# Latent-attention mixer: query-head factors and latent sums moved into spare PSUM columns, with rescheduled key/value scale and weight-split steps

A Trainium2 kernel in raw Bass, reviewed for correctness before it was run.

## The reference

~~~python
import math
import jax, jax.numpy as jnp
from jax import lax
import numpy as np
D_MODEL = 1024
BATCH = 1
SEQ = 512
DEPTH = 2
CHUNK = 64
N_MIXERS = 3
Q_BLOCK = 128
EPS = 1e-6
ROPE_THETA = 10000.0
NEG = -1e30
H_A = 16
DH_A = 64
H_IDX = 8
D_IDX = 64
D_IDX_ROPE = 32
TOPK_MAX = 256
T5_BUCKETS = 32
T5_MAX_DIST = 128
A_IN = 3 * H_A * DH_A + H_IDX * D_IDX + D_IDX + H_IDX
H_B = 16
Q_LORA = 256
KV_LORA = 128
QK_NOPE = 64
QK_ROPE = 32
V_DIM = 64
B_DOWN = Q_LORA + KV_LORA + QK_ROPE
H_C = 16
DH_C = 64
LEFT_CHUNKS = 8
REL_MAX_PAST = 128
REL_SPAN = REL_MAX_PAST + CHUNK
D_FF = 2816
CONV_W = 3
N_A = (DEPTH + 2) // N_MIXERS
N_B = (DEPTH + 1) // N_MIXERS
N_C = DEPTH // N_MIXERS
kernel_name = 'hybrid_chunk_causal_dsa_mla_band_convffn'
def rms_norm(x, g):
    xf = x.astype(jnp.float32)
    y = xf * lax.rsqrt(jnp.mean(xf * xf, axis=-1, keepdims=True) + EPS)
    return (y * g.astype(jnp.float32)).astype(x.dtype)
def rope_tables(seq, dim, dtype):
    inv = 1.0 / (ROPE_THETA ** (jnp.arange(0, dim, 2, dtype=jnp.float32) / dim))
    ang = jnp.arange(seq, dtype=jnp.float32)[:, None] * inv[None, :]
    return jnp.cos(ang).astype(dtype), jnp.sin(ang).astype(dtype)
def rope_tail(x, n_rot, cos, sin):
    xp, xr = x[..., :-n_rot], x[..., -n_rot:]
    x1, x2 = jnp.split(xr, 2, axis=-1)
    rot = jnp.concatenate([x1 * cos - x2 * sin, x1 * sin + x2 * cos], axis=-1)
    return jnp.concatenate([xp, rot], axis=-1)
def t5_bucket(rel):
    nb = T5_BUCKETS // 2
    max_exact = nb // 2
    n = jnp.abs(rel)
    large = max_exact + (jnp.log(jnp.maximum(n, 1).astype(jnp.float32) / max_exact)
                         / math.log(T5_MAX_DIST / max_exact) * (nb - max_exact)).astype(jnp.int32)
    large = jnp.minimum(large, nb - 1)
    return jnp.where(rel > 0, nb, 0) + jnp.where(n < max_exact, n, large)
def chunk_limit(pos):
    return (pos // CHUNK + 1) * CHUNK
def mixer_a(h, w_in, q_g, k_g, kidx_g, w_out, t5_bias):
    B, S, _ = h.shape
    topk = min(TOPK_MAX, S // 4)
    hd = H_A * DH_A
    q, k, v, qi, ki, wi = jnp.split(
        h @ w_in, [hd, 2 * hd, 3 * hd, 3 * hd + H_IDX * D_IDX, 3 * hd + H_IDX * D_IDX + D_IDX], axis=-1)
    q = rms_norm(q.reshape(B, S, H_A, DH_A), q_g)
    k = rms_norm(k.reshape(B, S, H_A, DH_A), k_g)
    v = v.reshape(B, S, H_A, DH_A)
    cos, sin = rope_tables(S, D_IDX_ROPE, h.dtype)
    qi = rope_tail(qi.reshape(B, S, H_IDX, D_IDX), D_IDX_ROPE, cos[:, None, :], sin[:, None, :])
    ki = rope_tail(rms_norm(ki, kidx_g), D_IDX_ROPE, cos, sin)
    pos = jnp.arange(S, dtype=jnp.int32)
    gather = jax.vmap(lambda arr, ib: arr[ib])
    def block(i):
        t0 = i * Q_BLOCK
        qb = lax.dynamic_slice_in_dim(q, t0, Q_BLOCK, axis=1)
        qib = lax.dynamic_slice_in_dim(qi, t0, Q_BLOCK, axis=1)
        wib = lax.dynamic_slice_in_dim(wi, t0, Q_BLOCK, axis=1)
        tq = t0 + jnp.arange(Q_BLOCK, dtype=jnp.int32)
        lim = chunk_limit(tq)
        sc = jnp.einsum('bqhd,bsd->bqhs', qib, ki).astype(jnp.float32) * (D_IDX ** -0.5)
        score = jnp.einsum('bqhs,bqh->bqs', jax.nn.relu(sc), wib.astype(jnp.float32)) * (H_IDX ** -0.5)
        score = jnp.where((pos[None, :] < lim[:, None])[None], score, -jnp.inf)
        _, idx = lax.top_k(score, topk)
        valid = idx < lim[None, :, None]
        ks = gather(k, idx)
        vs = gather(v, idx)
        logits = jnp.einsum('bqhd,bqkhd->bhqk', qb, ks).astype(jnp.float32) * (DH_A ** -0.5)
        bias = t5_bias[t5_bucket(idx - tq[None, :, None])]
        logits = logits + jnp.transpose(bias, (0, 3, 1, 2)).astype(jnp.float32)
        logits = jnp.where(valid[:, None], logits, NEG)
        p = jax.nn.softmax(logits, axis=-1).astype(vs.dtype)
        return jnp.einsum('bhqk,bqkhd->bqhd', p, vs)
    out = lax.map(block, jnp.arange(S // Q_BLOCK))
    out = jnp.transpose(out, (1, 0, 2, 3, 4)).reshape(B, S, hd)
    return out @ w_out
def mixer_b(h, w_down, qa_g, kva_g, w_uq, w_ukv, q_g, k_g, w_out):
    B, S, _ = h.shape
    cq, ckv, kr = jnp.split(h @ w_down, [Q_LORA, Q_LORA + KV_LORA], axis=-1)
    q = (rms_norm(cq, qa_g) @ w_uq).reshape(B, S, H_B, QK_NOPE + QK_ROPE)
    kv = (rms_norm(ckv, kva_g) @ w_ukv).reshape(B, S, H_B, QK_NOPE + V_DIM)
    k_nope, v = kv[..., :QK_NOPE], kv[..., QK_NOPE:]
    k = jnp.concatenate([k_nope, jnp.broadcast_to(kr[:, :, None, :], (B, S, H_B, QK_ROPE))], axis=-1)
    cos, sin = rope_tables(S, QK_ROPE, h.dtype)
    q = rope_tail(rms_norm(q, q_g), QK_ROPE, cos[:, None, :], sin[:, None, :])
    k = rope_tail(rms_norm(k, k_g), QK_ROPE, cos[:, None, :], sin[:, None, :])
    pos = jnp.arange(S, dtype=jnp.int32)
    scale = (QK_NOPE + QK_ROPE) ** -0.5
    def block(i):
        t0 = i * Q_BLOCK
        qb = lax.dynamic_slice_in_dim(q, t0, Q_BLOCK, axis=1)
        lim = chunk_limit(t0 + jnp.arange(Q_BLOCK, dtype=jnp.int32))
        logits = jnp.einsum('bqhd,bshd->bhqs', qb, k).astype(jnp.float32) * scale
        logits = jnp.where((pos[None, :] < lim[:, None])[None, None], logits, NEG)
        p = jax.nn.softmax(logits, axis=-1).astype(v.dtype)
        return jnp.einsum('bhqs,bshd->bqhd', p, v)
    out = lax.map(block, jnp.arange(S // Q_BLOCK))
    out = jnp.transpose(out, (1, 0, 2, 3, 4)).reshape(B, S, H_B * V_DIM)
    return out @ w_out
def mixer_c(h, w_in, q_g, k_g, rel_bias, w_out):
    B, S, _ = h.shape
    q, k, v = jnp.split(h @ w_in, 3, axis=-1)
    q = rms_norm(q.reshape(B, S, H_C, DH_C), q_g)
    k = rms_norm(k.reshape(B, S, H_C, DH_C), k_g)
    v = v.reshape(B, S, H_C, DH_C)
    pad = LEFT_CHUNKS * CHUNK
    band = pad + CHUNK
    kp = jnp.pad(k, ((0, 0), (pad, 0), (0, 0), (0, 0)))
    vp = jnp.pad(v, ((0, 0), (pad, 0), (0, 0), (0, 0)))
    qi = jnp.arange(CHUNK, dtype=jnp.int32)
    kj = jnp.arange(band, dtype=jnp.int32)
    dist = qi[:, None] - kj[None, :] + pad
    bias = rel_bias[:, jnp.clip(dist, -(CHUNK - 1), REL_MAX_PAST) + CHUNK - 1].astype(jnp.float32)
    scale = DH_C ** -0.5
    def chunk(c):
        t0 = c * CHUNK
        qc = lax.dynamic_slice_in_dim(q, t0, CHUNK, axis=1)
        kc = lax.dynamic_slice_in_dim(kp, t0, band, axis=1)
        vc = lax.dynamic_slice_in_dim(vp, t0, band, axis=1)
        key_ok = (t0 - pad + kj) >= 0
        logits = jnp.einsum('bqhd,bkhd->bhqk', qc, kc).astype(jnp.float32) * scale + bias
        logits = jnp.where(key_ok[None, None, None, :], logits, NEG)
        p = jax.nn.softmax(logits, axis=-1).astype(vc.dtype)
        return jnp.einsum('bhqk,bkhd->bqhd', p, vc)
    out = lax.map(chunk, jnp.arange(S // CHUNK))
    out = jnp.transpose(out, (1, 0, 2, 3, 4)).reshape(B, S, H_C * DH_C)
    return out @ w_out
def conv_ffn(h, w_up, conv_w, conv_b, w_down):
    S = h.shape[1]
    u = h @ w_up
    up = jnp.pad(u, ((0, 0), (CONV_W - 1, 0), (0, 0)))
    u = conv_b + sum(conv_w[j] * up[:, j:j + S] for j in range(CONV_W))
    gate, val = jnp.split(u, 2, axis=-1)
    return (jax.nn.silu(gate) * val) @ w_down
def setup_inputs(seed: int = 0) -> dict:
    key = jax.random.key(seed)
    ks = iter(jax.random.split(key, 32))
    f32 = jnp.float32
    def dense(shape, fan_in):
        return jax.random.normal(next(ks), shape, f32) * fan_in ** -0.5
    def gain(shape):
        return 1.0 + 0.05 * jax.random.normal(next(ks), shape, f32)
    def small(shape, s):
        return s * jax.random.normal(next(ks), shape, f32)
    return {
        'x': jax.random.normal(next(ks), (BATCH, SEQ, D_MODEL), f32),
        'norm_mix': gain((DEPTH, D_MODEL)),
        'norm_ffn': gain((DEPTH, D_MODEL)),
        't5_bias': small((T5_BUCKETS, H_A), 0.5),
        'a_w_in': dense((N_A, D_MODEL, A_IN), D_MODEL),
        'a_q_norm': gain((N_A, DH_A)),
        'a_k_norm': gain((N_A, DH_A)),
        'a_kidx_norm': gain((N_A, D_IDX)),
        'a_w_out': dense((N_A, H_A * DH_A, D_MODEL), H_A * DH_A),
        'b_w_down': dense((N_B, D_MODEL, B_DOWN), D_MODEL),
        'b_q_a_norm': gain((N_B, Q_LORA)),
        'b_kv_a_norm': gain((N_B, KV_LORA)),
        'b_w_uq': dense((N_B, Q_LORA, H_B * (QK_NOPE + QK_ROPE)), Q_LORA),
        'b_w_ukv': dense((N_B, KV_LORA, H_B * (QK_NOPE + V_DIM)), KV_LORA),
        'b_q_norm': gain((N_B, QK_NOPE + QK_ROPE)),
        'b_k_norm': gain((N_B, QK_NOPE + QK_ROPE)),
        'b_w_out': dense((N_B, H_B * V_DIM, D_MODEL), H_B * V_DIM),
        'c_w_in': dense((N_C, D_MODEL, 3 * H_C * DH_C), D_MODEL),
        'c_q_norm': gain((N_C, DH_C)),
        'c_k_norm': gain((N_C, DH_C)),
        'c_rel_bias': small((N_C, H_C, REL_SPAN), 0.5),
        'c_w_out': dense((N_C, H_C * DH_C, D_MODEL), H_C * DH_C),
        'f_w_up': dense((DEPTH, D_MODEL, 2 * D_FF), D_MODEL),
        'f_conv_w': dense((DEPTH, CONV_W, 2 * D_FF), CONV_W),
        'f_conv_b': small((DEPTH, 2 * D_FF), 0.01),
        'f_w_down': dense((DEPTH, D_FF, D_MODEL), D_FF),
    }
def reference(x, norm_mix, norm_ffn, t5_bias,
              a_w_in, a_q_norm, a_k_norm, a_kidx_norm, a_w_out,
              b_w_down, b_q_a_norm, b_kv_a_norm, b_w_uq, b_w_ukv, b_q_norm, b_k_norm, b_w_out,
              c_w_in, c_q_norm, c_k_norm, c_rel_bias, c_w_out,
              f_w_up, f_conv_w, f_conv_b, f_w_down):
    for layer in range(DEPTH):
        h = rms_norm(x, norm_mix[layer])
        kind = layer % N_MIXERS
        j = layer // N_MIXERS
        if kind == 0:
            m = mixer_a(h, a_w_in[j], a_q_norm[j], a_k_norm[j], a_kidx_norm[j], a_w_out[j], t5_bias)
        elif kind == 1:
            m = mixer_b(h, b_w_down[j], b_q_a_norm[j], b_kv_a_norm[j], b_w_uq[j], b_w_ukv[j],
                        b_q_norm[j], b_k_norm[j], b_w_out[j])
        else:
            m = mixer_c(h, c_w_in[j], c_q_norm[j], c_k_norm[j], c_rel_bias[j], c_w_out[j])
        x = x + m
        x = x + conv_ffn(rms_norm(x, norm_ffn[layer]), f_w_up[layer], f_conv_w[layer],
                         f_conv_b[layer], f_w_down[layer])
    return x
_drawn_inputs = setup_inputs
def setup_inputs(seed=0):
    import zlib
    import numpy as np
    out = dict(_drawn_inputs(seed))
    spreads = {}
    factors = {'a_q_norm': 5.39,
     'a_k_norm': 5.29,
     'b_q_a_norm': 8.0,
     'b_kv_a_norm': 5.328,
     'b_q_norm': 8.0,
     'b_k_norm': 8.0,
     'f_conv_b': 5.37}
    for name, (base, spread) in spreads.items():
        noise = np.random.default_rng([zlib.crc32(name.encode()), seed]).standard_normal(out[name].shape)
        drawn = base * np.exp(spread * noise) if base else spread * noise
        out[name] = __import__('jax').numpy.asarray(drawn.astype(out[name].dtype))
    for name, factor in factors.items():
        out[name] = (out[name] * factor).astype(out[name].dtype)
    return out
~~~

## The kernel before

This version passed the check below.

Parts that the change does not touch are left out, as marked.

~~~python
from contextlib import ExitStack
import numpy as np
import concourse.bass as bass
from concourse import mybir
F32 = mybir.dt.float32
F32R = mybir.dt.float32r
BF16 = mybir.dt.bfloat16
ALU = mybir.AluOpType
ACT = mybir.ActivationFunctionType
AX = mybir.AxisListType.X
P = 128
S = 512
D = 1024
KD = D // P
T = S // P
CHUNK = 64
EPS = 1e-6
NEG = -1e30
SCORE_OUT = -3.0e38
SCORE_TAKEN = -3.3e38
SCORE_CUT = -3.2e38
BIG = 3.0e38
H = 16
DH = 64
PAIRS = H // 2
H_IDX = 8
D_IDX = 64
ROT = 32
HALF = ROT // 2
TOPK = min(256, S // 4)
A_QI = 3 * D
A_KI = A_QI + H_IDX * D_IDX
A_SMALL = D_IDX + H_IDX
A_IN = A_KI + A_SMALL
AWAKE = 12
Q_LORA = 256
KV_LORA = 128
B_DOWN = Q_LORA + KV_LORA + ROT
DB = DH + ROT
QW = H * DB
SPLIT_FROM = 2
FF = 2816
FT = FF // P
CT = 2 * FT
UP_STEPS = FT // 2
SLOT = 2048
BLOCK_N = [128 * (b + 1) for b in range(T)]
ROW = sum(BLOCK_N)
UNITS = 3 * PAIRS
HALVES = 4 * T
Q_HALVES = 2 * T
SHARED_FROM = Q_HALVES - 2
HH = H // 2
U_PARTS = (((1, 0, 256), (0, 256, 128)), ((2, 0, 384),), ((3, 0, 512),))
U_COLS = (384, 384, 512)
G_COL_AT = 96
U_MASK = (0, 384, 768)
MASK_AT = {1: 0, 0: 256, 2: 384, 3: 768}
MIX_AT = (((1, 0), (1, 1), (0, 0)), ((2, 0), (2, 1), (2, 2)), ((3, 0), (3, 1), (3, 2), (3, 3)))
V_KIDX = 36 + 4 * 2 * CT
V_LAT = V_KIDX + D_IDX + 2 * ROT
V_COLS = V_LAT + Q_LORA + KV_LORA
C_COLS = P + 2 * T * HALF
SUMS_BANK = (4, 0, 7, 0)
SUMS_AT = (0, 0, 3 * P, 0)
AHEAD = 5
EARLY = (4, 2)
G_MIX, G_FFN = 0, 16
G_AQ, G_AK, G_BQ, G_BK = 32, 33, 34, 35
G_COLS = 36
U_A = 0
U_AOUT = U_A + 16
U_UP = [U_AOUT + KD, 0]
U_DOWN = [U_UP[0] + 2 * UP_STEPS, 0]
U_B = U_DOWN[0] + FT
U_BOUT = U_B + 6
U_UP[1] = U_BOUT + KD
U_DOWN[1] = U_UP[1] + 2 * UP_STEPS
U_END = U_DOWN[1] + FT
A_CHUNKS = [(A_KI, A_SMALL, "ki"), (A_QI, 512, "qi"), (0, 512, "q"), (512, 512, "q"),
            (D, 512, "k"), (D + 512, 512, "k"), (2 * D, 512, "v"), (2 * D + 512, 512, "v")]
ROUNDS = TOPK // 8
POOL_LO = (U_A + 6, U_A + 16)
TOPK_BEFORE = {3: 4, 4: 8, 5: 8, 6: 9}
TOPK_AMONG = {3: 4, 4: 5, 5: 5, 6: 5}
QI_FROM = 1
assert sum(TOPK_BEFORE.values()) + sum(TOPK_AMONG.values()) == 3 * ROUNDS
ORDER = {0: tuple(range(KD)), 1: (4, 5, 6, 7, 0, 1, 2, 3), 2: (2, 3, 0, 1, 4, 5, 6, 7),
# ... lines 89 to 93 left out
def unit_words(u):
# ... lines 95 to 102 left out
    if u < U_BOUT:
        return (4 * B_DOWN, 4 * B_DOWN, QW, QW, D, D)[u - U_B]
    if u < U_UP[1]:
        return D
# ... lines 107 to 138 left out
def hybrid_layers_kernel(nc, xt, vectors, t5_bias, a_in_wide, a_in_small, a_w_out, b_w_down, b_w_uq,
                         b_w_ukv, b_w_out, f_up, f_w_down, constants, bucket_of, out):
    bias_rows = nc.dram_tensor("bias_rows", [H, 640], F32, kind="Internal").ap()
    bias_tiles = nc.dram_tensor("bias_tiles", [H, P, S], F32, kind="Internal").ap()
    with ExitStack() as ctx:
        def sb(name, shape, dt=F32, scope=ctx):
            return scope.enter_context(nc.sbuf_tensor(name, shape, dt))
        def sem(name):
            return ctx.enter_context(nc.semaphore(name))
# ... lines 148 to 163 left out
        g_kidx = vec[:, V_KIDX:V_KIDX + D_IDX]
        g_bq = vec[:, V_KIDX + D_IDX:V_KIDX + D_IDX + ROT]
        g_bk = vec[:, V_KIDX + D_IDX + ROT:V_LAT]
        g_lat = vec[:, V_LAT:V_COLS]
        ident = con[:, 0:P]
# ... lines 169 to 174 left out
        std = sb("std", [P, T])
        rstd = sb("rstd", [P, T])
        neg_max = sb("neg_max", [P, 4, 2, 2])
        sums = sb("sums", [P, 4, 2, 2])
        inv_sum = sb("inv_sum", [P, 4, 2, 2])
        hs = sb("hs", [P, 2, H])
        hr = sb("hr", [P, 2, H])
        hf = sb("hf", [P, 2, H])
        small = sb("small", [P, T, 8])
        wi = sb("wi", [P, T, H_IDX])
# ... lines 185 to 221 left out
        ps = ctx.enter_context(nc.psum_tensor("ps", [P, 8, 512], F32))
# ... lines 223 to 230 left out
        corner = sb("corner", [P, S])
        rope = sb("rope", [P, 4, T, ROT])
        g_col = sb("g_col", [P, 4])
        stat = sb("stat", [P, 12, T])
        relu = [a_tmp[:, 1152 + 512 * j:1664 + 512 * j] for j in range(3)]
        a_sq = a_tmp[:, 2688:3200]
        ki_sq = a_tmp[:, 3200:3264]
        ki_feat = a_sq[0:A_SMALL, :]
        ki_raw = act[:, 21, 0:T * A_SMALL].rearrange("p (t n) -> p t n", t=T)
        qi_tmp = a_tmp[:, 3264:3520].rearrange("p (j n) -> p j n", j=2)
        bucket_t5 = act[0:32, 10:12].rearrange("p a n -> p (a n)")
        bucket, t5 = bucket_t5[:, 0:640], bucket_t5[:, 640:640 + H]
        bias_mask = [act[:, 16:19].rearrange("p a n -> p (a n)"), act[:, 19:22].rearrange("p a n -> p (a n)")]
        ki_w = act[:, 8:10].rearrange("p a n -> p (a n)")[:, 0:KD * A_SMALL]
        ki_w_hi = uq_hi[:, 0, 0:KD * A_SMALL]
        ki_w_lo = uq_lo[:, 0, 0:KD * A_SMALL]
        bias_sb = act[0:H, 22:24].rearrange("p a n -> p (a n)")[:, 0:640]
        lat = act[:, 0:4, 0:B_DOWN]
        lat_sq = qT[:, 12:16, :].rearrange("p a n -> p (a n)")[:, 0:T * B_DOWN].rearrange("p (t n) -> p t n", t=T)
        tails = act[:, 5, :].rearrange("p (j h d) -> p j h d", j=2, d=ROT)
        c_lo, c_hi = c_pair[:, :, 0, :], c_pair[:, :, 1, :]
        LAT_AT = (Q_LORA, 0, P)
        q_hi = w_hi[0:DB, :, D:SLOT].rearrange("p a (e n) -> p a e n", e=2)
        k_hi = w_lo[0:DB, :, D:SLOT].rearrange("p a (e n) -> p a e n", e=2)
        sum_q, sum_kv, sum_kr, m_tok2, m_inv, part, q_bias, s_sq, k_bias, s_kv, s_inv, kr_by = \
            (stat[:, j, :] for j in range(12))
        SC_AT = {1: 0, 2: 256, 3: 640}
        w_raw = [sem("w_raw0"), sem("w_raw1")]
        w_in = [sem(f"w_in{k}") for k in range(KD)]
        w_piece_hi, w_piece_lo, ki_w_in = sem("w_piece_hi"), sem("w_piece_lo"), sem("ki_w_in")
        w_hi_upper, w_lo_upper = sem("w_hi_upper"), sem("w_lo_upper")
        w_hi_done = sem("w_hi_done")
        w_lo_done = sem("w_lo_done")
        x_in = [sem(f"x_in{k}") for k in range(KD)]
        v_in = sem("v_in")
        b_in = sem("b_in")
        c_in = sem("c_in")
        zeroed = sem("zeroed")
        rows_mm = sem("rows_mm")
        rows_sb = sem("rows_sb")
        bias_out = sem("bias_out")
        act_seq, dve_seq, pool_seq = sem("act_seq"), sem("dve_seq"), sem("pool_seq")
        out_sem = sem("out_sem")
        x_new = {n: sem(f"x_new{n}") for n in range(1, 5)}
        hi_ok = sem("hi_ok")
        lo_ok = sem("lo_ok")
        sq_ok = sem("sq_ok")
        sq_total = sem("sq_total")
        ss_ok = sem("ss_ok")
        std_ok, rstd_ok = sem("std_ok"), sem("rstd_ok")
# ... lines 281 to 316 left out
        r_done = [sem(f"r_done{n}") for n in range(4)]
        f_done = [sem(f"f_done{n}") for n in range(2)]
        f_in = [sem(f"f_in{n}") for n in range(2)]
        f_t2 = [sem(f"f_t2{n}") for n in range(2)]
        f_t1 = [sem(f"f_t1{n}") for n in range(2)]
        f_t0 = [sem(f"f_t0{n}") for n in range(2)]
        f_silu = [sem(f"f_silu{n}") for n in range(2)]
        f_act = [sem(f"f_act{n}") for n in range(2)]
        pb_half, pb_done = sem("pb_half"), sem("pb_done")
        pb_raw = sem("pb_raw")
        pb_sq = sem("pb_sq")
        pb_krot = sem("pb_krot")
        pb_cT, pb_chi, pb_clo = sem("pb_cT"), sem("pb_chi"), sem("pb_clo")
        kv2_in = sem("kv2_in")
        kv_scaled = sem("kv_scaled")
        q_bias_ok, k_bias_ok = sem("q_bias_ok"), sem("k_bias_ok")
        s_kv_ok, s_inv_ok = sem("s_kv_ok"), sem("s_inv_ok")
        m_mm, m_bank = sem("m_mm"), sem("m_bank")
        m_tail = sem("m_tail")
        m_sq = sem("m_sq")
        m_red = sem("m_red")
        m_root = sem("m_root")
        m_rot = sem("m_rot")
        m_nope = sem("m_nope")
        m_tok = sem("m_tok")
        m_tp = sem("m_tp")
        v_ev = sem("v_ev")
        h_ev_act, h_ev_dve = sem("h_ev_act"), sem("h_ev_dve")
        corner_ok = sem("corner_ok")
        a_out_v = a_w_out[0].rearrange("(k p) n -> k p n", p=P)
        b_out_v = b_w_out[0].rearrange("(k p) n -> k p n", p=P)
        b_uq_v = b_w_uq[0].rearrange("(k p) n -> k p n", p=P)
        down_v = [f_w_down[l].rearrange("(k p) n -> k p n", p=P) for l in range(2)]
        block = ctx.enter_context(nc.Block())
        @block.sync
        def _(sp):
            def load(u, src, dst=None, k=None):
                s = u % 2 if k is None else k
                if not isinstance(u, int) or u >= 2:
                    sp.wait_ge(w_lo_done, u - 1)
                sp.dma_start(dst if dst is not None else raw[:, s, :], src).then_inc(w_raw[s], 16)
            for k in range(KD):
                sp.dma_start(xT[:, k, :], xt[:, k, :]).then_inc(x_in[k], 16)
                if k == 0:
                    sp.dma_start(gain, vectors[:, 0:G_COLS]).then_inc(v_in, 16)
                cols = slice((k % 4) * 512, (k % 4 + 1) * 512)
                sp.dma_start(raw[:, k // 4, cols], a_in_wide[0, k // 4, :, cols]).then_inc(w_in[k], 16)
                if k == 2:
                    sp.dma_start(ki_w.rearrange("p (s n) -> p s n", s=2), a_in_small.rearrange("s p n -> p s n"))\
# ... lines 366 to 406 left out
            load(U_B, b_w_down[0].rearrange("p (a n) -> p a n", a=2),
                 raw[:, 0, :].rearrange("p (a n) -> p a n", a=2)[:, :, 0:2 * B_DOWN])
            load(U_B + 1, b_w_down[1], raw[:, 1, 0:4 * B_DOWN])
            for s in range(2):
                load(U_B + 2 + s, b_uq_v[s], raw[:, s, 0:QW])
# ... lines 412 to 428 left out
        def _(pool):
# ... lines 430 to 448 left out
            def tables_of(t, lead):
                return (cos[:, t, :].unsqueeze(1).to_broadcast([P, lead, HALF]),
                        sin[:, t, :].unsqueeze(1).to_broadcast([P, lead, HALF]))
            pool.wait_ge(v_in, 16)
            pool.wait_ge(c_in, 16 * 2)
            for t in range(T):
                pool.wait_ge(pa_free, t + 1)
                kv = ki_tok[:, t, :].unsqueeze(1)
                rotate(1, kv[:, :, 32:48], kv[:, :, 48:64], *tables_of(t, 1), None)
                pool.tensor_copy(ki_tok[:, t, D_IDX:2 * D_IDX], ki_tok[:, t, 0:D_IDX]).then_inc(ki_rot, 1)
# ... lines 459 to 467 left out
            for j, g in enumerate((g_bq, g_bk)):
                for a in range(2):
                    own = g[:, a * HALF:(a + 1) * HALF].unsqueeze(1).to_broadcast([P, T, HALF])
                    other = g[:, (1 - a) * HALF:(2 - a) * HALF].unsqueeze(1).to_broadcast([P, T, HALF])
                    pool.tensor_tensor(rope[:, 2 * j, :, a * HALF:(a + 1) * HALF], cos, own, ALU.mult)
                    chain.then_wait(pool.tensor_tensor(rope[:, 2 * j + 1, :, a * HALF:(a + 1) * HALF], sin, other,
# ... lines 474 to 510 left out
            def turned(x, j, t, done):
                n = x.shape[1]
                t1, t2 = (rope_tmp[:, a, 0:n * ROT].rearrange("p (h d) -> p h d", d=ROT) for a in range(2))
                by_cos, by_sin = (rope[:, 2 * j + a, t, :].unsqueeze(1).to_broadcast([P, n, ROT]) for a in range(2))
                pool.tensor_tensor(t1, x, by_cos, ALU.mult)
                chain.then_wait(pool.tensor_tensor(
# ... lines 517 to 523 left out
            pool.tensor_scalar(raw[:, 0, 0:D], raw[:, 0, 0:D], g_col[:, 0:1], 1.0, ALU.mult, ALU.mult)\
                .then_inc(kv_scaled, 1)
            def kv_lo(q):
                cols = slice(q * D // 4, (q + 1) * D // 4)
                if q == 0:
# ... lines 529 to 535 left out
            def key_tail(t):
                x = lat[:, t, Q_LORA + KV_LORA:B_DOWN]
                pool.wait_ge(pb_sq, t // 2 + 1)
                turned(x.unsqueeze(1), 1, t, pb_krot)
                pool.wait_ge(pb_krot, t + 1)
                if t == 0:
                    pool.wait_ge(s_inv_ok, 2)
                chain.then_wait(pool.tensor_scalar(x, x, kr_by[:, t:t + 1], 1.0, ALU.mult, ALU.mult))
            def key_tails(w):
                g, half = w // 2, w % 2
                pool.wait_ge(m_nope, w + 1)
                tok = tok96[:, g % 2, half * HH * DB:(half + 1) * HH * DB]
                pool.tensor_tensor(tok.rearrange("p (h d) -> p h d", d=DB)[:, :, DH:DB],
                                   lat[:, g - T, Q_LORA + KV_LORA:B_DOWN].unsqueeze(1).to_broadcast([P, HH, ROT]),
                                   hf[:, w % 2, 0:HH].unsqueeze(2).to_broadcast([P, HH, ROT]), ALU.mult)\
                    .then_inc(m_tok, 1)
            def last_query_tails(w):
                g, half = w // 2, w % 2
                pool.wait_ge(m_nope, w + 1)
                tok = tok96[:, g % 2, half * HH * DB:(half + 1) * HH * DB]
                pool.tensor_tensor(tok.rearrange("p (h d) -> p h d", d=DB)[:, :, DH:DB], tails[:, w % 2],
                                   hf[:, w % 2, 0:HH].unsqueeze(2).to_broadcast([P, HH, ROT]), ALU.mult)\
                    .then_inc(m_tok, 1)
            for w in range(Q_HALVES):
                pool.wait_ge(m_tail, w + 1)
                turned(tails[:, w % 2], 0, w // 2, m_rot)
                pool.wait_ge(m_rot, w + 1)
                if w < 4:
                    kv_lo(w)
            last_query_tails(Q_HALVES - 1)
            for t in range(T):
                key_tail(t)
                for w in (2 * (T + t), 2 * (T + t) + 1):
                    key_tails(w)
            def keys_lo(i, e):
                pool.wait_ge(split_hi, 4 * (i - SPLIT_FROM) + 2 * e + 1)
                pool.tensor_tensor(act_lo[0:DB, 8 + 2 * i + e, :], act[0:DB, 8 + 2 * i + e, :],
                                   k_hi[:, i % 2, e, :].bitcast(F32), ALU.subtract).then_inc(split_k_lo, 1)
            for u in range(UNITS):
                normed(1, u)
                if u and next_split(u - 1):
                    keys_lo(*next_split(u - 1))
        @block.scalar
        def _(sc):
            chain = Chain(sc, act_seq)
            def hi(u, free=None, n=None, k=None):
                s = u % 2 if k is None else k
                n = unit_words(u) if n is None else n
                sc.wait_ge(w_raw[s], 8 * (u - s) - 16)
                if free is not None:
                    sc.wait_ge(*free)
                sc.activation(w_hi[:, s, 0:n], raw[:, s, 0:n], ACT.Copy).then_inc(w_hi_done, 1)
            def features_hi(n, k, gain_at):
                if n == 0:
                    sc.wait_ge(x_in[k], 16)
                else:
                    sc.wait_ge(x_new[n], ORDER[n].index(k) + 1)
                sc.activation(h_hi[:, k, :], xT[:, k, :], ACT.Identity,
                              scale=gain[:, gain_at + k:gain_at + k + 1]).then_inc(hi_ok, 1)
# ... lines 595 to 628 left out
            def square(t, n, c):
# ... lines 630 to 633 left out
                sc.activation(a_sq[:, 0:n], ps[:, t, 0:n], ACT.Square,
                              scale=rstd[:, t:t + 1]).then_inc(pa_sq, 1)
                sqn += 1
                sc.wait_ge(pa_ss, sqn)
                sc.activation(hr[:, 0, 0:8], hs[:, 0, 0:8], ACT.Sqrt, bias=eps[:, 0:1],
                              scale=1.0 / DH).then_inc(pa_root, 1)
            def turned_out(kind, half, t):
# ... lines 641 to 664 left out
            for c, (c0, n, kind) in list(enumerate(A_CHUNKS))[1:]:
# ... lines 666 to 676 left out
                for t in token_tiles(kind):
                    if kind == "qi":
                        sc.wait_ge(pa_done, rows_done(c, t))
                        sc.activation(qi_tok[0][:, t, :], ps[:, t, 0:n], ACT.Identity,
                                      scale=rstd[:, t:t + 1]).then_inc(qi_raw, 1)
                    elif kind in "qk":
                        square(t, n, c)
                        if c == 2 and t == 0:
                            turned_out("ki", 0, 0)
                    else:
                        sc.wait_ge(pa_done, rows_done(c, t))
                        bank = t if c == 6 else 4 + t
                        sc.activation(v[:, t, (c - 6) * 512:(c - 5) * 512], ps[:, bank, :], ACT.Identity,
                                      scale=rstd[:, t:t + 1]).then_inc(v_free, 1)
                        if c == len(A_CHUNKS) - 1 and t < 2:
                            exps(0, 1, t)
# ... lines 693 to 697 left out
                if c == 1:
# ... lines 699 to 702 left out
                    for t in range(T):
                        sc.wait_ge(ki_out, 2)
                        chain.then_wait(sc.activation(ki_sq, ki_raw[:, t, 0:D_IDX], ACT.Square,
                                                      scale=rstd[:, t:t + 1], accum_out=small[:, t, 0:1]))
                        sc.activation(small[:, t, 1:2], small[:, t, 0:1], ACT.Sqrt, bias=eps[:, 0:1],
                                      scale=1.0 / D_IDX).then_inc(ki_root, 1)
# ... lines 709 to 849 left out
            def both_banks(w, c0, c1):
                n = 4 * (DB if w < Q_HALVES else 2 * DH)
                return ps[:, 2 * (w % 2):2 * (w % 2) + 2, 0:n].rearrange("p c (h d) -> p c h d", h=4)[:, :, :, c0:c1]
            def raw_tails(w):
# ... lines 854 to 872 left out
            def values(w):
                t = (w - Q_HALVES) // 2
                sc.activation(v[:, t, (w % 2) * 512:(w % 2 + 1) * 512].rearrange("p (c h d) -> p c h d", c=2, d=DH),
                              both_banks(w, DH, 2 * DH), ACT.Identity, scale=s_inv[:, t:t + 1]).then_inc(v_ev, 1)
            def head_roots(w):
                t = (w // 2) % T
# ... lines 879 to 898 left out
            for w in range(HALVES + 2):
# ... lines 900 to 903 left out
                elif w < HALVES:
                    if w == Q_HALVES:
                        sc.wait_ge(s_inv_ok, 2)
                    values(w)
                if 2 <= w < HALVES and w not in (Q_HALVES, Q_HALVES + 1):
# ... lines 909 to 924 left out
                if w == 6:
                    sc.wait_ge(k_bias_ok, 1)
                    sc.activation(s_kv, s_sq, ACT.Sqrt, scale=1.0 / KV_LORA).then_inc(s_kv_ok, 1)
            exps(1, 1, 0)
            exps(1, 1, 1)
# ... lines 930 to 934 left out
        def _(dve):
# ... lines 936 to 947 left out
            def prepare_lo(n, k, gain_at):
                dve.wait_ge(hi_ok, KD * n + ORDER[n].index(k) + 1)
                dve.scalar_tensor_tensor(h_lo[:, k, :], xT[:, k, :], gain[:, gain_at + k:gain_at + k + 1],
                                         h_hi[:, k, :].bitcast(F32), ALU.mult, ALU.subtract)\
# ... lines 952 to 957 left out
            def token_rstd(n):
                dve.wait_ge(std_ok, n + 1)
                dve.reciprocal(rstd[:], std[:]).then_inc(rstd_ok, 1)
                dve.wait_ge(rstd_ok, n + 1)
            dve.wait_ge(v_in, 16)
# ... lines 963 to 990 left out
            def head_factors():
                chain.then_wait(dve.reciprocal(hf[:, 0, 0:8], hr[:, 0, 0:8]))
            def rotate_queries(t):
                qv = qi_tok[0][:, t, :].rearrange("p (h d) -> p h d", d=D_IDX)
                x1, x2 = qv[:, :, 32:48], qv[:, :, 48:64]
                c = cos[:, t, :].unsqueeze(1).to_broadcast([P, H_IDX, HALF])
                s = sin[:, t, :].unsqueeze(1).to_broadcast([P, H_IDX, HALF])
                t1, t2 = (qi_tmp[:, j, :].rearrange("p (h f) -> p h f", f=HALF) for j in range(2))
                dve.tensor_tensor(t1, x2, s, ALU.mult)
# ... lines 1000 to 1048 left out
            def inverse_sums(n, u):
                slot, parts = u % 4, len(U_PARTS[u % 3])
                dve.wait_ge(e_ok[n], 2 * u + 2)
                dve.reciprocal(inv_sum[:, slot, :, 0:parts], sums[:, slot, :, 0:parts]).then_inc(r_ok[n], 1)
            sqn = 0
            ixn = 0
            topk_done = 0
            for c, (c0, n, kind) in list(enumerate(A_CHUNKS))[1:]:
# ... lines 1057 to 1060 left out
                if c == 1:
# ... lines 1062 to 1067 left out
                    for t in range(T):
                        dve.wait_ge(ki_root, t + 1)
                        chain.then_wait(dve.reciprocal(small[:, t, 2:3], small[:, t, 1:2]))
                        chain.then_wait(dve.tensor_tensor(small[:, t, 3:4], small[:, t, 2:3], rstd[:, t:t + 1],
                                                          ALU.mult))
                        dve.scalar_tensor_tensor(ki_tok[:, t, 0:D_IDX], ki_raw[:, t, 0:D_IDX], small[:, t, 3:4],
                                                 g_kidx, ALU.mult, ALU.mult)
                        dve.tensor_scalar(wi[:, t, :], ki_raw[:, t, D_IDX:A_SMALL], rstd[:, t:t + 1],
                                          (D_IDX * H_IDX) ** -0.5, ALU.mult, ALU.mult).then_inc(pa_free, 1)
                for t in token_tiles(kind):
# ... lines 1078 to 1081 left out
                    elif kind in "qk":
# ... lines 1083 to 1092 left out
                        dve.scalar_tensor_tensor(qi_tok[c % 2][:, t, :].rearrange("p (h d) -> p h d", d=DH),
                                                 ps[:, t, :].rearrange("p (h d) -> p h d", d=DH),
                                                 rstd[:, t:t + 1],
                                                 hf[:, 0, 0:8].unsqueeze(2).to_broadcast([P, 8, DH]),
                                                 ALU.mult, ALU.mult).then_inc(pa_free, 1)
                    among = TOPK_AMONG.get(c, 0)
# ... lines 1099 to 1220 left out
                        act_lo(n, 1, 1)
                    else:
                        lo(U_UP[l] + 2 * i + 2, SLOT, 0)
                    taps(i, (0, 1))
                    scaled(i, 2, first)
                    scaled(i, 3, first)
                    taps(i, (2, 3))
                    if last:
                        lo(U_DOWN[l] + 1)
                    dve.wait_ge(f_t0[l], 4 * i + 4)
                    for q in range(2):
                        dve.wait_ge(f_silu[l], 2 * i + q + 1)
                        dve.tensor_tensor(act[:, 2 * i + q, :], cv[:, q, :], cv[:, 2 + q, :], ALU.mult)\
                            .then_inc(f_act[l], 1)
                    if not last:
                        lo(U_UP[l] + 2 * i + 3, SLOT, 1)
                ffn_step(0, first=True)
                with dve.Fori(1, UP_STEPS - 1) as i:
                    ffn_step(i)
                ffn_step(UP_STEPS - 1, last=True)
            attention(0)
            onto_residual(0, U_AOUT, KD, 1, G_FFN, U_UP[0])
            feed_forward(0)
            onto_residual(1, U_DOWN[0], FT, 2, G_MIX + KD, U_B)
            def upper_less(k):
                dve.wait_ge(w_hi_done, U_B + 3 + k)
                dve.scalar_tensor_tensor(uq_lo[:, k, :], raw[:, k, 0:QW], g_col[:, 1 + k:2 + k],
                                         uq_hi[:, k, :].bitcast(F32), ALU.mult, ALU.subtract).then_inc(w_lo_done, 1)
            def latents_raw(t):
                dve.wait_ge(pb_done, t + 1)
                dve.tensor_copy(lat[:, t, :], ps[:, t, 0:B_DOWN]).then_inc(pb_raw, 1)
            def latents_lo(t):
                cols = slice(t * P, (t + 1) * P)
                dve.wait_ge(pb_chi, t + 1)
                dve.tensor_tensor(c_lo[:, :, cols], ps[:, 4 + t, 0:3 * P].rearrange("p (j n) -> p j n", n=P),
                                  c_hi[:, :, cols].bitcast(F32), ALU.subtract).then_inc(pb_clo, 1)
            def q_biases(pair):
                ts = slice(2 * pair, 2 * pair + 2)
                dve.wait_ge(pb_sq, pair + 1)
                chain.then_wait(dve.tensor_reduce(sum_q[:, ts], lat_sq[:, ts, 0:Q_LORA], AX, ALU.add))
                dve.scalar_tensor_tensor(q_bias[:, ts], sum_q[:, ts], EPS / Q_LORA, part[:, ts], ALU.mult, ALU.add)\
                    .then_inc(q_bias_ok, 1)
            def k_sums():
                dve.tensor_reduce(sum_kv, lat_sq[:, :, Q_LORA:Q_LORA + KV_LORA], AX, ALU.add)
                chain.then_wait(dve.tensor_reduce(sum_kr, lat_sq[:, :, Q_LORA + KV_LORA:B_DOWN], AX, ALU.add))
            def k_biases():
                dve.scalar_tensor_tensor(s_sq, m_tok2, EPS * KV_LORA, sum_kv, ALU.mult, ALU.add)
                chain.then_wait(dve.tensor_tensor(sum_kr, sum_kr, m_inv, ALU.mult))
                dve.scalar_tensor_tensor(k_bias, sum_kr, EPS / KV_LORA, s_sq, ALU.add, ALU.mult).then_inc(k_bias_ok, 1)
            latents_raw(0)
            upper_less(0)
            latents_raw(1)
            upper_less(1)
            token_rstd(2)
            dve.tensor_tensor(m_tok2, std[:], std[:], ALU.mult)
            dve.scalar_tensor_tensor(part, std[:], EPS * EPS, std[:], ALU.mult, ALU.mult)
            chain.then_wait(dve.scalar_tensor_tensor(m_inv, rstd[:], 1.0 / (DB * KV_LORA), rstd[:], ALU.mult, ALU.mult))
            latents_lo(0)
            latents_raw(2)
# ... lines 1280 to 1286 left out
            def head_sums(w):
                n = DB if w < Q_HALVES else DH
                if w == 0:
                    for c in range(2):
# ... lines 1291 to 1296 left out
                dve.wait_ge(m_sq, w + 2)
                dve.tensor_reduce(hs[:, w % 2, 0:HH], b_sq[:, 0:HH * n].rearrange("p (h d) -> p h d", d=n), AX, ALU.add)\
                    .then_inc(m_red, 1)
            def turned_heads(w):
                t, c = (w // 2) % T, 3 if w % 2 else 1
                dve.wait_ge(m_tp, w + 1)
                bank = ps[0:DB, 4 + c, :].rearrange("p (h n) -> p h n", n=P)
                if w < Q_HALVES:
                    dve.tensor_scalar(qT[0:DB, 4 * c:4 * c + 4, t * P:(t + 1) * P], bank, q_scale[0:DB, 1:2], None,
                                      ALU.mult).then_inc(h_ev_dve, 1)
                else:
                    dve.tensor_copy(act[0:DB, 8 + 4 * c:12 + 4 * c, t * P:(t + 1) * P], bank).then_inc(h_ev_dve, 1)
            def token_heads(w):
                return tok96[:, (w // 2) % 2, (w % 2) * HH * DB:(w % 2 + 1) * HH * DB]
            def normed_heads(w):
                half = w % 2
                n = 4 * (DB if w < Q_HALVES else 2 * DH)
                dve.wait_ge(m_root, w + 1)
                if w > Q_HALVES:
                    dve.wait_ge(m_tok, w - 1)
                chain.then_wait(dve.reciprocal(hf[:, w % 2, 0:HH], hr[:, w % 2, 0:HH]))
                if w >= 4:
                    dve.wait_ge(m_tp, w - 3)
                dve.tensor_tensor(token_heads(w).rearrange("p (c h d) -> p c h d", c=2, d=DB)[:, :, :, 0:DH],
                                  ps[:, 2 * half:2 * half + 2, 0:n].rearrange("p c (h d) -> p c h d", h=4)[:, :, :, 0:DH],
                                  hf[:, w % 2, 0:HH].rearrange("p (c h) -> p c h", c=2).unsqueeze(3)
                                  .to_broadcast([P, 2, 4, DH]), ALU.mult).then_inc(m_nope, 1)
            def query_tails(w):
                dve.wait_ge(m_rot, w + 1)
                dve.tensor_tensor(token_heads(w).rearrange("p (h d) -> p h d", d=DB)[:, :, DH:DB], tails[:, w % 2],
                                  hf[:, w % 2, 0:HH].unsqueeze(2).to_broadcast([P, HH, ROT]), ALU.mult)\
                    .then_inc(m_tok, 1)
            for w in range(HALVES + 2):
                if w < HALVES:
                    head_sums(w)
                    if 0 < w < Q_HALVES:
                        query_tails(w - 1)
                    elif w >= Q_HALVES + 2:
                        turned_heads(w - 2)
                    normed_heads(w)
                    if w == 0:
                        latents_lo(3)
                    if w in (Q_HALVES, Q_HALVES + 1):
                        turned_heads(w - 2)
                if w == 1:
                    q_biases(1)
                if w == 2:
                    k_sums()
                if w == 4:
                    k_biases()
                if w == Q_HALVES - 1:
                    dve.wait_ge(s_kv_ok, 1)
                    dve.tensor_tensor(kr_by, s_kv, rstd[:], ALU.mult).then_inc(s_inv_ok, 1)
                    dve.reciprocal(s_inv, s_kv).then_inc(s_inv_ok, 1)
                if w == HALVES:
                    dve.wait_ge(corner_ok, 1)
                    logits(1, 0)
                if w == HALVES + 1:
                    logits(1, 1)
                    inverse_sums(1, 0)
                if w >= HALVES:
                    turned_heads(w - 2)
            logits(1, 2)
            attention(1)
            onto_residual(2, U_BOUT, KD, 3, G_FFN + KD, U_UP[1])
            feed_forward(1)
            onto_residual(3, U_DOWN[1], FT, 4, 0, U_END)
        @block.tensor
        def _(pe):
            def token_sums(n):
                bank, at = SUMS_BANK[n], SUMS_AT[n]
                pe.wait_ge(zeroed, 2)
                pe.wait_ge(sq_total, KD - 1 + n)
                pe.wait_ge(lo_ok, KD * (n + 1))
                for t in range(T):
                    ins = pe.matmul(ps[:, bank, at + t:at + t + 1], sq[:, 0, t * P:(t + 1) * P], ones[:, 0:1],
                                    start=True, stop=True)
                ins.then_inc(ss_ok, 1)
            def scores(n, u):
# ... lines 1376 to 1378 left out
                if n == 0:
# ... lines 1380 to 1385 left out
                    for b, at, w in U_PARTS[j]:
                        for e in range(2):
                            part, rows = slice(e * DH, (e + 1) * DH), slice(b * P, (b + 1) * P)
                            ins = pe.matmul(ps[:, score_bank(u, e), at:at + w], qT[part, i, rows],
                                            act[part, 8 + i, 0:w], start=mask_in_bias(n, u, e),
                                            stop=mask_in_bias(n, u, e) or at + w == U_COLS[j])
                            if at + w == U_COLS[j]:
# ... lines 1393 to 1434 left out
            def depth_by_parts(k):
                cols = slice(k * 512, (k + 1) * 512)
                for part in range(3):
                    if part == 0:
                        pe.wait_ge(hi_ok, k + 1)
                        if k < 3:
                            pe.wait_ge(w_piece_hi, k + 1)
                        else:
                            pe.wait_ge(w_hi_done, 3)
                    elif part == 1:
                        pe.wait_ge(lo_ok, k + 1)
                    elif k < 3:
# ... lines 1447 to 1449 left out
                    for t in token_tiles("qi"):
                        tok = slice(t * P, (t + 1) * P)
                        ins = pe.matmul(ps[:, t, :], (h_lo if part == 1 else h_hi)[:, k, tok],
                                        (w_lo if part == 2 else w_hi)[:, 0, cols], start=k == 0 and part == 0,
                                        stop=False)
                return ins
# ... lines 1456 to 1636 left out
            def feed_forward(l):
                n = 2 * l + 1
                def roots_between():
                    pe.wait_ge(rstd_ok, n + 1)
                    for t in range(T):
                        ins = pe.transpose(ps[:, 1, t * P:(t + 1) * P], rstd[:, t:t + 1].to_broadcast([P, P]), ident)
                    ins.then_inc(bc_ok, 1)
                def channels(i, q, first, sums=False, roots=False):
# ... lines 1645 to 1690 left out
            for j in range(4):
                if j == 2:
                    pe.wait_ge(w_lo_done, U_B + 1)
                for t in (2, 3, 0, 1):
                    pe.wait_ge(lo_ok, 2 * KD + max(j + 1, ORDER[2].index(t)))
                    ins = down(j, t)
            ins.then_inc(pb_half, 1)
# ... lines 1698 to 1708 left out
            def head_product(w):
# ... lines 1710 to 1714 left out
                else:
# ... lines 1716 to 1718 left out
                    else:
                        pe.wait_ge(v_ev, w - 1 - Q_HALVES)
                if w < Q_HALVES:
                    for k in range(2):
# ... lines 1723 to 1759 left out
            for w in range(3, HALVES + 2):
                if w < HALVES:
                    head_product(w)
                if w >= HALVES:
                    u = w - HALVES
                    pe.wait_ge(m_nope, HALVES - 1 + u)
                    pe.wait_ge(v_ev, Q_HALVES - 1 + u)
                    pe.wait_ge(h_ev_act, tiles_out_act(Q_HALVES + 2 * (u + 1)))
                    scores(1, u)
                turn_heads(w - 2)
# ... lines 1770 to 1795 left out
def kernel(**inputs):
# ... lines 1797 to 1808 left out
    arrays = {
        "xt": a["x"][0].T.reshape(KD, P, S).transpose(1, 0, 2),
        "vectors": np.concatenate([columns(
            a["norm_mix"], a["norm_ffn"], np.tile(a["a_q_norm"][0], 2), np.tile(a["a_k_norm"][0], 2),
# ... lines 1813 to 1826 left out
    for name in arrays:
        arrays[name] = np.ascontiguousarray(arrays[name])
        aps[name] = nc.dram_tensor(f"in_{name}", arrays[name].shape, F32, kind="ExternalInput").ap()
    aps["out"] = nc.dram_tensor("out_y", (P, KD, S), F32, kind="ExternalOutput").ap()
# ... lines 1831 to 1835 left out
~~~

## The change

In the second layer's mixer, many small Vector operations read two SBUF operands and so compete with GpSimd for the shared SBUF read port. The change puts one operand of those operations, the query-head reciprocals and the three latent sums, into columns 416 to 511 of PSUM bank 3, which neither the latents nor the query heads occupy. A second reciprocal and the semaphore `m_factor` supply the query tails. The key/value inverse moves to the start of the last query step, and the fourth quarter of the low weight split moves behind step 5 to spread the GpSimd load.

~~~diff
--- before.py
+++ after.py
@@ -35,8 +35,9 @@
 AWAKE = 12
 Q_LORA = 256
 KV_LORA = 128
 B_DOWN = Q_LORA + KV_LORA + ROT
+KV_LO_BEHIND = (0, 1, 2, 5)
 DB = DH + ROT
 QW = H * DB
 SPLIT_FROM = 2
 FF = 2816
@@ -251,10 +252,10 @@
         c_lo, c_hi = c_pair[:, :, 0, :], c_pair[:, :, 1, :]
         LAT_AT = (Q_LORA, 0, P)
         q_hi = w_hi[0:DB, :, D:SLOT].rearrange("p a (e n) -> p a e n", e=2)
         k_hi = w_lo[0:DB, :, D:SLOT].rearrange("p a (e n) -> p a e n", e=2)
-        sum_q, sum_kv, sum_kr, m_tok2, m_inv, part, q_bias, s_sq, k_bias, s_kv, s_inv, kr_by = \
-            (stat[:, j, :] for j in range(12))
+        m_tok2, m_inv, part, q_bias, s_sq, k_bias, s_kv, s_inv, kr_by = \
+            (stat[:, j, :] for j in range(9))
         SC_AT = {1: 0, 2: 256, 3: 640}
         w_raw = [sem("w_raw0"), sem("w_raw1")]
         w_in = [sem(f"w_in{k}") for k in range(KD)]
         w_piece_hi, w_piece_lo, ki_w_in = sem("w_piece_hi"), sem("w_piece_lo"), sem("ki_w_in")
@@ -337,8 +338,9 @@
         m_red = sem("m_red")
         m_root = sem("m_root")
         m_rot = sem("m_rot")
         m_nope = sem("m_nope")
+        m_factor = sem("m_factor")
         m_tok = sem("m_tok")
         m_tp = sem("m_tp")
         v_ev = sem("v_ev")
         h_ev_act, h_ev_dve = sem("h_ev_act"), sem("h_ev_dve")
@@ -559,10 +561,10 @@
             for w in range(Q_HALVES):
                 pool.wait_ge(m_tail, w + 1)
                 turned(tails[:, w % 2], 0, w // 2, m_rot)
                 pool.wait_ge(m_rot, w + 1)
-                if w < 4:
-                    kv_lo(w)
+                if w in KV_LO_BEHIND:
+                    kv_lo(KV_LO_BEHIND.index(w))
             last_query_tails(Q_HALVES - 1)
             for t in range(T):
                 key_tail(t)
                 for w in (2 * (T + t), 2 * (T + t) + 1):
@@ -1241,8 +1243,11 @@
             attention(0)
             onto_residual(0, U_AOUT, KD, 1, G_FFN, U_UP[0])
             feed_forward(0)
             onto_residual(1, U_DOWN[0], FT, 2, G_MIX + KD, U_B)
+            spare = ps[:, 3, B_DOWN:]
+            q_factors = [spare[:, a * HH:(a + 1) * HH] for a in range(2)]
+            sum_q, sum_kv, sum_kr = (spare[:, 2 * HH + a * T:2 * HH + (a + 1) * T] for a in range(3))
             def upper_less(k):
                 dve.wait_ge(w_hi_done, U_B + 3 + k)
                 dve.scalar_tensor_tensor(uq_lo[:, k, :], raw[:, k, 0:QW], g_col[:, 1 + k:2 + k],
                                          uq_hi[:, k, :].bitcast(F32), ALU.mult, ALU.subtract).then_inc(w_lo_done, 1)
@@ -1320,14 +1325,21 @@
                 dve.tensor_tensor(token_heads(w).rearrange("p (c h d) -> p c h d", c=2, d=DB)[:, :, :, 0:DH],
                                   ps[:, 2 * half:2 * half + 2, 0:n].rearrange("p c (h d) -> p c h d", h=4)[:, :, :, 0:DH],
                                   hf[:, w % 2, 0:HH].rearrange("p (c h) -> p c h", c=2).unsqueeze(3)
                                   .to_broadcast([P, 2, 4, DH]), ALU.mult).then_inc(m_nope, 1)
+                if w < Q_HALVES - 1:
+                    dve.reciprocal(q_factors[w % 2], hr[:, w % 2, 0:HH]).then_inc(m_factor, 1)
             def query_tails(w):
                 dve.wait_ge(m_rot, w + 1)
+                dve.wait_ge(m_factor, w + 1)
                 dve.tensor_tensor(token_heads(w).rearrange("p (h d) -> p h d", d=DB)[:, :, DH:DB], tails[:, w % 2],
-                                  hf[:, w % 2, 0:HH].unsqueeze(2).to_broadcast([P, HH, ROT]), ALU.mult)\
+                                  q_factors[w % 2].unsqueeze(2).to_broadcast([P, HH, ROT]), ALU.mult)\
                     .then_inc(m_tok, 1)
             for w in range(HALVES + 2):
+                if w == Q_HALVES - 1:
+                    dve.wait_ge(s_kv_ok, 1)
+                    dve.tensor_tensor(kr_by, s_kv, rstd[:], ALU.mult).then_inc(s_inv_ok, 1)
+                    dve.reciprocal(s_inv, s_kv).then_inc(s_inv_ok, 1)
                 if w < HALVES:
                     head_sums(w)
                     if 0 < w < Q_HALVES:
                         query_tails(w - 1)
@@ -1343,12 +1355,8 @@
                 if w == 2:
                     k_sums()
                 if w == 4:
                     k_biases()
-                if w == Q_HALVES - 1:
-                    dve.wait_ge(s_kv_ok, 1)
-                    dve.tensor_tensor(kr_by, s_kv, rstd[:], ALU.mult).then_inc(s_inv_ok, 1)
-                    dve.reciprocal(s_inv, s_kv).then_inc(s_inv_ok, 1)
                 if w == HALVES:
                     dve.wait_ge(corner_ok, 1)
                     logits(1, 0)
                 if w == HALVES + 1:
~~~

## The check

The check is the build for the chip, then a run in the instruction-level simulator with its race detector on. The run must end, and the outputs must be finite and agree with the reference within bounds. The ways it can end:

A. it passes
B. a data race: two accesses to the same memory (SBUF, PSUM or DRAM) that nothing orders, a PSUM bank conflict among them
C. a semaphore race: a wait that different increments can meet, or an increment or clear that is not ordered with a wait and can change what the wait sees
D. deadlock or hang: instructions wait on each other for ever, whether the build finds the cycle, the simulator stops, or the run times out
E. NaN or inf turns up in an output or on the way
F. wrong values: finite, but they differ from the reference by more than the check allows
G. a read of memory that was never written or still holds another tile's data, or an access out of bounds
H. the build refuses the kernel: no space, an operand or instruction that the hardware rules do not allow, or a check of the builder such as low-precision accumulation
I. the chip stops the program with an error

## The review, before the run

**Space and bytes.** `spare = ps[:, 3, B_DOWN:]` starts at column 416 and holds 96 columns. The factors take 16 of them and the sums take 12. Latents fill columns 0:416 of bank 3 and query heads fill 0:384, so no bytes overlap while queries run.

Key/value heads use `4 * 2 * DH` = 512 columns, and step 9 is the first to put them in bank 3. That product reuses the banks of step 7, so it should wait for `m_nope` at 8. `query_tails(6)`, the last factor reader, precedes `normed_heads(7)` on the Vector queue. The guard `if w < Q_HALVES - 1` stops the extra reciprocal after w = 6. `sum_kr` is last read at w = 4. The bytes are safe.

**Counts.** `m_factor` gets one increment for each w from 0 to 6, seven in all. `query_tails(w)` waits for w + 1, at most 7. There is one producer and one consumer, so neither a stall nor a semaphore race follows. `m_tok` still reaches 8 with the GpSimd tail for step 7, which reads `hf` in SBUF.

**hr reuse.** The second reciprocal reads `hr[:, w % 2]` after `m_nope` has fired. ScalarE rewrites that slot at w + 2, after the reduction of w + 2, which is later on the same Vector queue. This is safe.

**Moved inverse.** At w = 7 the Vector engine now waits for `s_kv_ok` before `head_sums(7)`. ScalarE produces it at the end of its step 6, from `k_bias_ok` set at Vector step 4 and roots that need `head_sums(6)`. Nothing visible in that step needs Vector step 7, so no cycle shows.

**`KV_LO_BEHIND`.** The four quarters still run once each and in order. The last one moves to GpSimd step 5, before the key/value products at step 8. The visible query steps do not depend on it.

**Operand rules and numerics.** All new PSUM data is fp32. Each changed binary operation has at most one PSUM input. GpSimd touches none of it. The arithmetic is unchanged. The `stat` rows are renumbered consistently, and the sums are used only by the Vector engine in the code shown.

**Bank sharing: the place that deserves the least trust.** Bank 3 is not idle during the query loop. Odd head products write banks 2 and 3 on all 128 partitions, and ScalarE reads those banks for squares and tails. The Vector engine now also touches bank 3 at every step, even ones included.

Take w = 1. `normed_heads(1)` ends with `.then_inc(m_nope, 1)`, which raises `m_nope` to 2. That is the release TensorE needs to start product 3 into banks 2 and 3. The very next Vector instruction is `dve.reciprocal(q_factors[w % 2], hr[:, w % 2, 0:HH]).then_inc(m_factor, 1)`, a write into bank 3.

At w = 2, `query_tails(1)` reads bank 3 and a further reciprocal writes it, while product 3 or its ScalarE square may be active. Only the Vector engine waits on `m_factor`. In the TensorE loop, `head_product(3)` precedes `turn_heads(1)`, so a `m_tok` wait in the turn could not order that product either. The same pattern repeats for products 5 and 7.

Before the change these operands were in `hf` in SBUF, so releasing the bank at `m_nope` was correct. Now the release comes before the last Vector accesses to the bank.

The Trainium skill's page "PSUM — Partial Sum Buffer" says two engines in one bank and one 32-partition quadrant at once collide even on disjoint columns, and that guarding should go by bank. The disjoint columns therefore do not close this suspicion. A detector that compares only bytes would let it through, and that is the main route to a pass.

**Smaller doubts.** `q_biases(0)` may write its sum in bank 3 near the end of the down projection or near product 1, which is the same kind of sharing. The `start` flag of a product clears written-bits over bank 3 but not data, so the factors survive it.

Chances: A 0.34, B 0.57, C 0.01, D 0.03, E 0.01, F 0.02, G 0.01, H 0.01, I 0.00.

Forecast: B

## The result

The version failed with a data race.

~~~text
PsumBankConflict: PSUM bank conflict (core 0): DVE WRITE(ps) and the earlier PE WRITE(ps) both use PSUM bank 3, partitions 0-31, and nothing orders them: the earlier instruction is PE instruction #3083 and engine DVE is only synchronized with PE instructions through #3071. Two engines may not access one 2048-byte PSUM bank within the same 32-partition quadrant at the same time, reads included and whether or not their bytes overlap (here partitions 0-127 on PE and 0-127 on DVE): the bank is one single-ported RAM per partition and the hardware does not arbitrate. On trn2 the NEFF runs to completion and NRT reports TRAINIUM_NC_ERROR_TYPE_PSUM_COLLISION (NRT_EXEC_COMPLETED_WITH_ERR, code 1004), a colliding read can return corrupted data and a colliding Activation or DVE write is mostly dropped; measured for every pairing of a PE write, an Activation read or write and a DVE read or write in one block, clean across quadrants and across banks. Order the two with a semaphore wait, or put them on different banks. (neuron-cc's scheduler fences such pairs, in a pass concourse does not run; Tile serializes the accesses to each PSUM bank.)
Prior Instruction I-6667 :  PE Matmult out=[dt.float32@ps_set+1536:[[4096, 128], [1, 416]]] in=[dt.float32r@w_hi_set+3296:[[4096, 128], [1, 416]], dt.float32r@h_lo_set+3968:[[4096, 128], [1, 128]]] start_tensor_calc=False stop_tensor_calc=True tile_size=(128, 128) tile_position=(0, 0)  update:S[pb_done]++1
Current Instruction I-3578 : DVE TensorReduce wait:S[pb_sq]>=1 out=[dt.float32@ps_set+1968:[[4096, 128], [1, 2]]] in=[dt.float32@qT_set+6144:[[8192, 128], [416, 2], [1, 256]]] op=AluOpType.add axis=AxisListType.X  update:S[dve_seq]++1
~~~

## The repair

A later version passed the same check. Against the failing version:

~~~diff
--- before.py
+++ after.py
@@ -247,20 +247,20 @@
         ki_w_lo = uq_lo[:, 0, 0:KD * A_SMALL]
         bias_sb = act[0:H, 22:24].rearrange("p a n -> p (a n)")[:, 0:640]
         lat = act[:, 0:4, 0:B_DOWN]
         lat_sq = qT[:, 12:16, :].rearrange("p a n -> p (a n)")[:, 0:T * B_DOWN].rearrange("p (t n) -> p t n", t=T)
         tails = act[:, 5, :].rearrange("p (j h d) -> p j h d", j=2, d=ROT)
         c_lo, c_hi = c_pair[:, :, 0, :], c_pair[:, :, 1, :]
         LAT_AT = (Q_LORA, 0, P)
         q_hi = w_hi[0:DB, :, D:SLOT].rearrange("p a (e n) -> p a e n", e=2)
         k_hi = w_lo[0:DB, :, D:SLOT].rearrange("p a (e n) -> p a e n", e=2)
-        m_tok2, m_inv, part, q_bias, s_sq, k_bias, s_kv, s_inv, kr_by = \
-            (stat[:, j, :] for j in range(9))
+        sum_q, sum_kv, sum_kr, m_tok2, m_inv, part, q_bias, s_sq, k_bias, s_kv, s_inv, kr_by = \
+            (stat[:, j, :] for j in range(12))
         SC_AT = {1: 0, 2: 256, 3: 640}
         w_raw = [sem("w_raw0"), sem("w_raw1")]
         w_in = [sem(f"w_in{k}") for k in range(KD)]
         w_piece_hi, w_piece_lo, ki_w_in = sem("w_piece_hi"), sem("w_piece_lo"), sem("ki_w_in")
         w_hi_upper, w_lo_upper = sem("w_hi_upper"), sem("w_lo_upper")
         w_hi_done = sem("w_hi_done")
         w_lo_done = sem("w_lo_done")
         x_in = [sem(f"x_in{k}") for k in range(KD)]
         v_in = sem("v_in")
@@ -333,19 +333,18 @@
         q_bias_ok, k_bias_ok = sem("q_bias_ok"), sem("k_bias_ok")
         s_kv_ok, s_inv_ok = sem("s_kv_ok"), sem("s_inv_ok")
         m_mm, m_bank = sem("m_mm"), sem("m_bank")
         m_tail = sem("m_tail")
         m_sq = sem("m_sq")
         m_red = sem("m_red")
         m_root = sem("m_root")
         m_rot = sem("m_rot")
         m_nope = sem("m_nope")
-        m_factor = sem("m_factor")
         m_tok = sem("m_tok")
         m_tp = sem("m_tp")
         v_ev = sem("v_ev")
         h_ev_act, h_ev_dve = sem("h_ev_act"), sem("h_ev_dve")
         corner_ok = sem("corner_ok")
         a_out_v = a_w_out[0].rearrange("(k p) n -> k p n", p=P)
         b_out_v = b_w_out[0].rearrange("(k p) n -> k p n", p=P)
         b_uq_v = b_w_uq[0].rearrange("(k p) n -> k p n", p=P)
         down_v = [f_w_down[l].rearrange("(k p) n -> k p n", p=P) for l in range(2)]
@@ -1238,21 +1237,18 @@
                         lo(U_UP[l] + 2 * i + 3, SLOT, 1)
                 ffn_step(0, first=True)
                 with dve.Fori(1, UP_STEPS - 1) as i:
                     ffn_step(i)
                 ffn_step(UP_STEPS - 1, last=True)
             attention(0)
             onto_residual(0, U_AOUT, KD, 1, G_FFN, U_UP[0])
             feed_forward(0)
             onto_residual(1, U_DOWN[0], FT, 2, G_MIX + KD, U_B)
-            spare = ps[:, 3, B_DOWN:]
-            q_factors = [spare[:, a * HH:(a + 1) * HH] for a in range(2)]
-            sum_q, sum_kv, sum_kr = (spare[:, 2 * HH + a * T:2 * HH + (a + 1) * T] for a in range(3))
             def upper_less(k):
                 dve.wait_ge(w_hi_done, U_B + 3 + k)
                 dve.scalar_tensor_tensor(uq_lo[:, k, :], raw[:, k, 0:QW], g_col[:, 1 + k:2 + k],
                                          uq_hi[:, k, :].bitcast(F32), ALU.mult, ALU.subtract).then_inc(w_lo_done, 1)
             def latents_raw(t):
                 dve.wait_ge(pb_done, t + 1)
                 dve.tensor_copy(lat[:, t, :], ps[:, t, 0:B_DOWN]).then_inc(pb_raw, 1)
             def latents_lo(t):
                 cols = slice(t * P, (t + 1) * P)
@@ -1320,26 +1316,25 @@
                 if w > Q_HALVES:
                     dve.wait_ge(m_tok, w - 1)
                 chain.then_wait(dve.reciprocal(hf[:, w % 2, 0:HH], hr[:, w % 2, 0:HH]))
                 if w >= 4:
                     dve.wait_ge(m_tp, w - 3)
                 dve.tensor_tensor(token_heads(w).rearrange("p (c h d) -> p c h d", c=2, d=DB)[:, :, :, 0:DH],
                                   ps[:, 2 * half:2 * half + 2, 0:n].rearrange("p c (h d) -> p c h d", h=4)[:, :, :, 0:DH],
                                   hf[:, w % 2, 0:HH].rearrange("p (c h) -> p c h", c=2).unsqueeze(3)
                                   .to_broadcast([P, 2, 4, DH]), ALU.mult).then_inc(m_nope, 1)
-                if w < Q_HALVES - 1:
-                    dve.reciprocal(q_factors[w % 2], hr[:, w % 2, 0:HH]).then_inc(m_factor, 1)
             def query_tails(w):
+                factors = ps[:, 2 * ((w + 1) % 2) + 1, B_DOWN:B_DOWN + HH]
+                dve.wait_ge(m_tail, w + 2)
+                chain.then_wait(dve.reciprocal(factors, hr[:, w % 2, 0:HH]))
                 dve.wait_ge(m_rot, w + 1)
-                dve.wait_ge(m_factor, w + 1)
                 dve.tensor_tensor(token_heads(w).rearrange("p (h d) -> p h d", d=DB)[:, :, DH:DB], tails[:, w % 2],
-                                  q_factors[w % 2].unsqueeze(2).to_broadcast([P, HH, ROT]), ALU.mult)\
-                    .then_inc(m_tok, 1)
+                                  factors.unsqueeze(2).to_broadcast([P, HH, ROT]), ALU.mult).then_inc(m_tok, 1)
             for w in range(HALVES + 2):
                 if w == Q_HALVES - 1:
                     dve.wait_ge(s_kv_ok, 1)
                     dve.tensor_tensor(kr_by, s_kv, rstd[:], ALU.mult).then_inc(s_inv_ok, 1)
                     dve.reciprocal(s_inv, s_kv).then_inc(s_inv_ok, 1)
                 if w < HALVES:
                     head_sums(w)
                     if 0 < w < Q_HALVES:
                         query_tails(w - 1)
~~~

## Which parts matter

Each of these was run through the same check:

- only the part of the repair at lines 256 to 257 (from `m_tok2, m_inv, part, q_bias, s_sq, k_bias, s_kv, s_inv, kr_by = \`) of the failing version: failed with a data race, as before
- only the part of the repair at lines 1329 to 1336 (from `if w < Q_HALVES - 1:`) of the failing version: failed with a data race, as before
- the repair without its part at lines 342 to 342 (from `m_factor = sem("m_factor")`) of the failing version: passed the check
- the repair without its part at lines 1247 to 1249 (from `spare = ps[:, 3, B_DOWN:]`) of the failing version: failed with a data race, as before

## Why

**The fault.** The change put the latent sums into the unused columns of PSUM bank 3, and bank 3 also holds the latents of token tile 3:

`sum_q, sum_kv, sum_kr = (spare[:, 2 * HH + a * T:2 * HH + (a + 1) * T] for a in range(3))`, with `spare = ps[:, 3, B_DOWN:]`.

**The two instructions.**
- The Vector instruction writes `ps_set+1968`. Bank 3 starts at 3 × 512 = 1536, so this is column 432 = 416 + 16, the start of `sum_q`. It writes two elements, reads two rows of 256 and waits for `pb_sq` at 1. That is the first `tensor_reduce` of `q_biases(0)`.
- The earlier PE matmul writes `ps_set+1536`, 416 columns, and increments `pb_done`. Its `h_lo` offset 3968 is 7 × 512 + 384, so it is depth block 7 of tile 3.

The columns 0:416 and 432:434 do not overlap, but they are in one bank on the same partitions.

**Why nothing orders them.** `q_biases(0)` waits for `pb_sq` at 1, which concerns the squares of tiles 0 and 1. Each `latents_raw(t)` waits for `pb_done` at t + 1, and the last one printed before the left-out lines is `latents_raw(2)`. The message says the Vector engine was synchronized with PE only through #3071, while the matmul is #3083. So no wait covering the last matmul of tile 3 had been passed. While the sums were in SBUF, `q_biases(0)` needed nothing from tile 3.

**What the repair does.** It puts the sums back into SBUF rows of `stat` (12 rows again) and deletes the `spare` lines. It computes the factors later, in a bank chosen by parity.

**What the part runs decide.**
- Restoring only the `stat` names failed as before. The lines at 1247 to 1249 bind `sum_q`, `sum_kv` and `sum_kr` again inside the Vector block, so the sums stayed in bank 3.
- The repair without the removal of those lines also failed with a data race, although the factors had already moved. Sums in bank 3 are therefore enough to fail.
- Changing only the factor code failed too, with the sums untouched.
- Leaving the `m_factor` semaphore declared passed. An unused semaphore is harmless.

So the `stat` names and the deletion of 1247 to 1249 work as a pair. This is a cure: the reduce no longer touches PSUM as an output.

**The factors.** The second reciprocal wrote bank 3 after the `m_nope` increment of the same step. For an odd step, such as w = 1, the next odd query product uses banks 2 and 3. If that product starts on `m_nope`, the same hazard exists; its waits are in left-out lines.

The repair writes the factors of w at step w + 1, in bank `2 * ((w + 1) % 2) + 1`, which holds product w + 1. This comes after `head_sums(w + 1)` and after the new `dve.wait_ge(m_tail, w + 2)`, so the squares and raw tails of that product have been taken. It comes before `normed_heads(w + 1)` raises `m_nope`. On the lines shown the bank is then the Vector engine's alone, and the race detector found no conflict there.

**Not settled.** No run moved the sums while leaving the old factors, so whether the factors alone would fail is not run. The first conflict hides any later one.

**Unrelated.** `KV_LO_BEHIND` and the earlier placement of `kr_by` and `s_inv` stay in the passing version.

## On a chip

Yes, if the two overlap in time: the page "PSUM — Partial Sum Buffer" of the Trainium skill, and the tool message, say that the run ends with error 1004 and that a colliding Vector write is mostly dropped, even at disjoint columns. A lost `sum_q` would give wrong query biases. No run on a chip is shown.

## The review in hindsight

The forecast, B, was right. The deciding step was to reason by bank: "The disjoint columns therefore do not close this suspicion."

The ranking was off. The conflict that stopped the run was filed under "Smaller doubts": "`q_biases(0)` may write its sum in bank 3 near the end of the down projection". The printed lines allowed a firmer statement: `q_biases` waits only for `pb_sq` at pair + 1, and the last latent copy printed before the gap, `latents_raw(2)`, waits only for `pb_done` at 3, while bank 3 is filled by tile 3. The calls of `q_biases(0)` and `latents_raw(3)` are in left-out lines, so their order could not be read.

The main argument, on `m_nope` and product 3, is plausible, but it was stated as "the release TensorE needs", although the waits of that product are in left-out lines. No run shown tests the factors by themselves. The checks of `KV_LO_BEHIND` and of the moved inverse were right, since both remain in the version that passed.

## What to carry to other kernels

When an SBUF operand moves into unused PSUM columns, list every other engine's access to that whole bank over the operand's lifetime, and find a wait ordering each against the new access; disjoint columns do not count. An instruction whose old waits covered only its own inputs now also needs to wait for whatever else fills the bank. Check that the bank's other users have all been waited for before the access, and that the access completes before the increment that releases the bank. In a partial repair, check that a later local binding of the same name does not undo it.
